# A change to a kernel

A Trainium2 kernel in raw Bass. Each change is traced through the code before it is run; then its result is given, and at the end why.

## The inputs

From the reference program:

~~~python
D_MODEL = 1024
BATCH = 1
SEQ = 256
DEPTH = 2
HEAD_DIM = 64
FOX_HEADS = 4
NSA_HEADS = 6
NSA_KV_HEADS = 2
DSA_HEADS = 6
MIX_WIDTH = (FOX_HEADS + NSA_HEADS + DSA_HEADS) * HEAD_DIM
ROPE_THETA = 10000.0
Q_BLOCK = 128
NSA_Q_BLOCK = 64
CMP_LEN = 32
CMP_STRIDE = 16
CMP_HIDDEN = 2 * HEAD_DIM
SEL_BLOCK = 64
SEL_TOPN = 16
WINDOW = 512
IDX_HEADS = 4
IDX_DIM = 64
DSA_TOPK = 256
N_EXPERTS = 64
N_GROUPS = 8
TOPK_GROUPS = 4
MOE_TOPK = 8
EXPERT_DIM = 256
SHARED_DIM = 256
ROUTED_SCALE = 2.5
MOE_BLOCK = 256
ALPHA = (2 * DEPTH) ** 0.25
BETA = (8 * DEPTH) ** -0.25
LN_EPS = 1e-5
NEG = -1e30
FORCE = 1e6
N_IN = sum(width for _, width in SEGMENTS)
kernel_name = 'hybrid_fox_nsa_dsa_moe_deepnorm'
_drawn_inputs = setup_inputs
def setup_inputs(seed: int = 0) -> dict:
    key = jax.random.key(seed)
    ks = jax.random.split(key, 24)
    def nrm(k, shape, scale):
        return jax.random.normal(k, shape, jnp.float32) * scale
    L = DEPTH
    return {
        'x': nrm(ks[0], (BATCH, SEQ, D_MODEL), 1.0),
        'w_in': nrm(ks[1], (L, D_MODEL, N_IN), D_MODEL ** -0.5),
        'fox_forget_bias': 3.0 + nrm(ks[2], (L, FOX_HEADS), 0.5),
        'cmp_pos_k': nrm(ks[3], (L, CMP_LEN, HEAD_DIM), 0.1),
        'cmp_w1_k': nrm(ks[4], (L, CMP_LEN * HEAD_DIM, CMP_HIDDEN), (CMP_LEN * HEAD_DIM) ** -0.5),
        'cmp_w2_k': nrm(ks[5], (L, CMP_HIDDEN, HEAD_DIM), CMP_HIDDEN ** -0.5),
        'cmp_pos_v': nrm(ks[6], (L, CMP_LEN, HEAD_DIM), 0.1),
        'cmp_w1_v': nrm(ks[7], (L, CMP_LEN * HEAD_DIM, CMP_HIDDEN), (CMP_LEN * HEAD_DIM) ** -0.5),
        'cmp_w2_v': nrm(ks[8], (L, CMP_HIDDEN, HEAD_DIM), CMP_HIDDEN ** -0.5),
        'w_out': nrm(ks[9], (L, MIX_WIDTH, D_MODEL), MIX_WIDTH ** -0.5 * BETA),
        'ln1_g': 1.0 + nrm(ks[10], (L, D_MODEL), 0.01),
        'ln1_b': nrm(ks[11], (L, D_MODEL), 0.01),
        'w_router': nrm(ks[12], (L, D_MODEL, N_EXPERTS), D_MODEL ** -0.5),
        'b_router': nrm(ks[13], (L, N_EXPERTS), 0.01),
        'w_gate': nrm(ks[14], (L, N_EXPERTS, D_MODEL, EXPERT_DIM), D_MODEL ** -0.5),
        'w_up': nrm(ks[15], (L, N_EXPERTS, D_MODEL, EXPERT_DIM), D_MODEL ** -0.5),
        'w_down': nrm(ks[16], (L, N_EXPERTS, EXPERT_DIM, D_MODEL), EXPERT_DIM ** -0.5 * BETA),
        'ws_gate': nrm(ks[17], (L, D_MODEL, SHARED_DIM), D_MODEL ** -0.5),
        'ws_up': nrm(ks[18], (L, D_MODEL, SHARED_DIM), D_MODEL ** -0.5),
        'ws_down': nrm(ks[19], (L, SHARED_DIM, D_MODEL), SHARED_DIM ** -0.5 * BETA),
        'ln2_g': 1.0 + nrm(ks[20], (L, D_MODEL), 0.01),
        'ln2_b': nrm(ks[21], (L, D_MODEL), 0.01),
    }
def setup_inputs(seed=0):
    import zlib
    import numpy as np
    out = dict(_drawn_inputs(seed))
    spreads = {}
    factors = {'cmp_pos_k': 4.265}
    for name, (base, spread) in spreads.items():
        noise = np.random.default_rng([zlib.crc32(name.encode()), seed]).standard_normal(out[name].shape)
        drawn = base * np.exp(spread * noise) if base else spread * noise
        out[name] = jnp.asarray(drawn.astype(out[name].dtype))
    for name, factor in factors.items():
        out[name] = (out[name] * factor).astype(out[name].dtype)
    return out
~~~

## The kernel

This version passes the check below. Parts that the changes do not touch are left out, as marked.

~~~python
import numpy as np
import concourse.bass as bass
from concourse import mybir
from contextlib import ExitStack
F32 = mybir.dt.float32
F32R = mybir.dt.float32r
BF16 = mybir.dt.bfloat16
I32 = mybir.dt.int32
ALU = mybir.AluOpType
ACT = mybir.ActivationFunctionType
AX = mybir.AxisListType.X
P = 128
DEPTH, D, T = 2, 1024, 256
TT = T // P
KD = D // P
HD = 64
FOX, NSA, GRP, DSA, IDX = 4, 6, 2, 6, 4
REP = NSA // GRP
SCALE = HD ** -0.5
PIECE = 256
N_IN_PIECES, N_OUT_PIECES = 11, 4
CROWS = 32
RING = 5
STREAM = [("in", c) for c in range(7)] + [("cmp", 0), ("cmp", 1)] + [("in", c) for c in range(7, 11)] + [("out", n) for n in range(4)]
CMP_LEN, CMP_STRIDE = 32, 16
NC = (T - CMP_LEN) // CMP_STRIDE + 1
CPAIRS = CMP_LEN // 2
TOPK = min(256, T // 4)
NE, EF = 64, 256
NGRP = 8
MOE_TOPK = 8
PAIRS = NE // 2
SLOTS = 64
ROUNDS = T // SLOTS
EW = KD * 2 * EF + (EF // P) * D
EGU = KD * 2 * EF
ROUTED_SCALE = 2.5
ALPHA = (2 * DEPTH) ** 0.25
LN_EPS = 1e-5
NEG = -1e30
TAKEN = -3.0e38
BIG = 3.0e38
ROPE_PIECES = (0, 1, 7, 8, 9, 10)
TURNED = (0, 1, 3, 4, 5, 7, 8, 9, 10)
TILE_OF = {0: 0, 4: 4, 5: 6, 7: 8, 8: 10, 9: 12, 10: 14}
T_IQ, T_IK, T_DK, T_FQ, T_FK, T_NQ, T_KS, T_DQ, T_KW = 0, 2, 3, 4, 6, 8, 11, 12, 15
V_W, V_D, V_MISC, V_S, V_F = 0, 128, 192, 218, 346
VCOLS = 602
M_F, M_G, M_W = V_MISC, V_MISC + 4, V_MISC + 22
UNITS = ([("fox", 0, 0), ("fox", 1, 1)]
         + [(k, 2 + r, r) for r in range(REP) for k in ("slc", "win")]
         + [("dsa", 5 + i, i) for i in range(3)])
NU = len(UNITS)
TURNS = []
# ... lines 55 to 58 left out
TURN_OF_UNIT = {u: v for v, (k, u) in enumerate(TURNS) if k == "unit"}
class Order:
    def __init__(self, eng, sem):
        self.eng, self.sem, self.n = eng, sem, 0
    def mark(self, ins):
        self.n += 1
        ins.then_inc(self.sem, 1)
    def link(self, ins):
        self.mark(ins)
        self.eng.wait_ge(self.sem, self.n)
    def settle(self):
        if self.n:
            self.eng.wait_ge(self.sem, self.n)
    def restart(self):
        self.settle()
        self.eng.sem_clear(self.sem)
        self.n = 0
def build(nc, x, pieces, rows, small, moe_w, ws, router, lnw, consts, out, dbg=None):
    ctx = ExitStack()
    with ctx:
        at = [(nc.sbuf_base + 63) // 64 * 64]
        def place(name, shape, dt=F32, where=None):
            size = int(np.prod(shape[1:])) * (2 if dt == BF16 else 4)
            size = (size + 31) // 32 * 32
            start = at[0] if where is None else where[0]
            t = nc.alloc_sbuf_tensor_at(name, shape, dt, offset=start)
            if where is None:
                at[0] += size
            else:
                where[0] += size
            return t
        ex = [place(f"expert_weights{s}", [P, 2, EW]) for s in range(2)]
        ring_at = at[0]
        piece = [place(f"piece{s}", [P, KD, PIECE]) for s in range(RING)]
        moe_at, ring_end = [ring_at], at[0]
        x_sb = place("x_sb", [P, TT, D])
        xT = place("xT", [P, KD, T])
# ... lines 96 to 138 left out
        assert at[0] <= nc.sbuf_usable_end
        cmask_f = place("cmask_f", [P, P], where=[ring_at])
        wsh = place("shared_weights", [P, EW], where=[shared_at])
        lnp = place("ln_rows", [P, 2, D], where=[ln_at])
        ra = [route_at]
        wr = place("router_w", [P, KD, NE], where=ra)
        rt = place("route", [P, 5, TT, NE], where=[ln_at + 4 * 2 * D + 0])
        xs = [place(f"x_part{j}", [P, TT, D], BF16, where=moe_at) for j in range(3)]
        xgT = [place(f"gathered{s}", [P, KD, P], F32, where=moe_at) for s in range(2)]
        y_hi = place("y_hi", [P, D], F32R, where=moe_at)
        y_lo = place("y_lo", [P, D], F32R, where=moe_at)
        rest = place("x_rest", [P, TT, D], F32, where=[moe_at[0] - 8 * D])
        hot = [place(f"hot{s}", [P, TT, P], BF16, where=moe_at) for s in range(2)]
        hotT = [place(f"hotT{s}", [P, T], F32R, where=moe_at) for s in range(2)]
        h_sb = place("h_sb", [P, EF], F32, where=moe_at)
        hT = place("hT", [P, EF // P, P], F32, where=moe_at)
        sig = place("sig", [P, EF], F32, where=moe_at)
        assert moe_at[0] <= ring_end
        gw2 = place("gate_weights", [P, TT, NE, 3], BF16, where=ra)
        gwr = place("gate_rest", [P, NE], F32, where=ra)
        gslot = place("gate_slot", [P, 2], F32, where=ra)
        flag = place("overflow", [1, 1], I32, where=ra)
        rsm = place("route_small", [P, 24], F32, where=ra)
        assert ra[0] <= route_at + 4 * 2 * CPAIRS * CROWS + 4 * PIECE, ra[0] - route_at
        shT = place("shared_hT", [P, 2, T], F32, where=[ring_at + 6 * TT * D])
        shS = place("shared_sig", [P, 2, T], F32, where=[ring_at + 6 * TT * D + 4 * D])
        psum = ctx.enter_context(nc.psum_tensor("psum", [P, 8, 512], F32))
        bank = [psum[:, b, :] for b in range(8)]
        names = []
        def sem(name):
            s = ctx.enter_context(nc.semaphore(name))
            names.append(s)
            return s
        once = ctx.enter_context(nc.semaphore("constants_loaded"))
        stored = ctx.enter_context(nc.semaphore("output_stored"))
        piece_ld = [sem(f"piece_loaded{s}") for s in range(RING)]
        gu_ld = [sem(f"gate_up_loaded{s}") for s in range(2)]
        dn_ld = [sem(f"down_loaded{s}") for s in range(2)]
        small_ld, ln_ld, ws_ld, wr_ld = sem("smalls_loaded"), sem("ln_rows_loaded"), sem("shared_loaded"), sem("router_loaded")
        xt_ps, xt_sb = sem("x_transposed"), sem("xT_ready")
        proj = sem("projected")
        out_dve, out_act = sem("projection_rotated"), sem("projection_copied")
        hq_dve, hq_act = sem("rotated_heads"), sem("plain_heads")
        turned, turned_out = sem("heads_transposed"), sem("heads_in_sbuf")
        dots, dots_out = sem("index_dots"), sem("index_relu")
        dots_free = sem("index_relu_used")
        dmask_ready = sem("dsa_mask_ready")
        misc_rd, gate_exp, gates_ready = sem("misc_ready"), sem("gate_exp"), sem("gates_ready")
        fabs, fln, lf_ready, cum, c_ready = sem("fox_abs"), sem("fox_ln"), sem("fox_log_forget"), sem("fox_cumsum"), sem("fox_rows_ready")
# ... lines 188 to 197 left out
        logits, lg_exp, sel_ready, ranks, routed_ready = sem("router_logits"), sem("router_exp"), sem("selected"), sem("ranks"), sem("routes_ready")
        sh_ps, sh_exp, sh_h, sh_dn = sem("shared_gate_up"), sem("shared_exp"), sem("shared_h"), sem("shared_down")
        dve_own, act_own, pool_own = sem("vector_order"), sem("scalar_order"), sem("pool_order")
        class Sweep:
            def __init__(self, tag):
                self.hot, self.gat, self.xg, self.hotT = sem(tag + "hot_ready"), sem(tag + "gathered"), sem(tag + "gathered_sb"), sem(tag + "hotT_ready")
                self.gu, self.ex, self.h = sem(tag + "gate_up"), sem(tag + "sigmoid"), sem(tag + "h_ready")
                self.ht_ps, self.ht = sem(tag + "h_transposed"), sem(tag + "hT_ready")
                self.dn, self.yh, self.yl, self.sc = sem(tag + "down"), sem(tag + "y_hi_ready"), sem(tag + "y_lo_ready"), sem(tag + "added_back")
        main, over = Sweep("main_"), Sweep("over_")
        over_ld = sem("over_loaded")
        def ps_proj(c, t):
            return bank[(2 * c + t) % 4][:, 0:PIECE]
        def proj_out(c):
            if c in ROPE_PIECES:
                return out_dve, 2 * ROPE_PIECES.index(c) + 1
            if c in (4, 5):
                return hq_ready(c)
            return out_act, 2 * [2, 3, 6].index(c) + 1
        def hq_ready(c):
            if c in ROPE_PIECES:
                return hq_dve, 2 * ROPE_PIECES.index(c) + 1
            return hq_act, 2 * [3, 4, 5].index(c) + 1
        with nc.Block() as block:
            @block.sync
            def _(sp):
                for dst, src in ((x_sb[:, :, :], x.rearrange("b (t p) d -> p (b t) d", p=P)),
                                 (ident[:, :], consts["ident"]), (cmask_f[:, :], consts["cmask"]),
                                 (upper[:, :, :], consts["upper"]),
                                 (rope_cs[:, :, :, :], consts["rope"]), (misc_c[:, :], consts["misc"]),
                                 (ones[:, :], consts["ones"])):
                    sp.dma_start(dst, src).then_inc(once, 16)
                sp.wait_ge(once, 16 * 7)
            @block.vector
            def _(dve):
                dve.wait_ge(once, 16 * 7)
                nc.vector.tensor_copy(identb[:, :], ident[:, :])
                for a in range(2):
                    nc.vector.tensor_copy(cmask[:, a, :], cmask_f[:, :])
        with nc.Fori(0, DEPTH) as layer:
            def of(t):
                return t[bass.ds(layer, 1)]
            with nc.Block() as block:
                @block.sync
                def _(sp):
                    sp.dma_start(smalls[:, :], of(small).rearrange("l p c -> p (l c)")).then_inc(small_ld, 16)
                    sp.dma_start(biases[:, :], of(rows)[0].partition_broadcast(P)).then_inc(small_ld, 16)
                    def load_piece(n):
                        if n >= RING:
                            what, m = STREAM[n - RING]
                            if what == "in":
                                sp.wait_ge(proj, 2 * m + 2)
                            else:
                                sp.wait_ge(hid, 1)
                        sp.dma_start(piece[n % RING][:, :, :],
                                     of(pieces)[0, n].rearrange("p (k c) -> p k c", k=KD)).then_inc(piece_ld[n % RING], 16)
                    def load_pair(s, which, pair):
                        a, b, ld = ((0, EGU, gu_ld), (EGU, EW, dn_ld))[which]
                        sp.dma_start(ex[s][:, :, a:b],
                                     of(moe_w)[0, bass.ds(pair * 2, 2), :, a:b].rearrange("e p c -> p e c")).then_inc(ld[s], 16)
# ... lines 258 to 266 left out
                    sp.wait_ge(o_sb, 8)
                    sp.dma_start(wsh[:, :], of(ws)[0]).then_inc(ws_ld, 16)
                    sp.dma_start(lnp[:, :, :].rearrange("p a d -> p (a d)"),
                                 of(lnw)[0, 0].partition_broadcast(P)).then_inc(ln_ld, 16)
# ... lines 271 to 292 left out
                def _(pe):
                    def turn_x(first, t, banks):
                        for g in range(2):
                            for j in range(4):
                                mm = pe.transpose(banks[g][:, j * P:(j + 1) * P], x_sb[:, t, (g * 4 + j) * P:(g * 4 + j + 1) * P], ident[:, :])
                            mm.then_inc(xt_ps, 1)
# ... lines 299 to 312 left out
                    def turn_heads(c):
                        for t in range(TT):
                            j = turns.index((c, t))
                            writer, count = hq_ready(c)
                            pe.wait_ge(writer, count + t)
                            if j >= 2:
                                pe.wait_ge(turned_out, j - 1)
                            b, src = bank[4 + j % 2], hq[:, (2 * c + t) % 4, :]
                            for q in range(1 if c == 3 else 2):
                                mm = pe.transpose(b[:, q * P:(q + 1) * P], src[:, q * P:(q + 1) * P], ident[:, :])
                            mm.then_inc(turned, 1)
                    def pair_dots(b0, b1, tq, tk, more=True):
                        for q, (a, w) in enumerate(((0, P), (P, 2 * P))):
                            for h, b in ((0, b0), (1, b1)):
                                r = slice(h * HD, (h + 1) * HD)
                                mm = pe.matmul(b[:, a:a + w], qkT[r, tq, q * P:(q + 1) * P], qkT[r, tk, 0:w],
                                               start=(q == 0), stop=not more, skip_group_check=True)
                        return mm
                    def index_dots(i):
                        if i == 0:
                            pe.wait_ge(turned_out, 4)
                        else:
                            pe.wait_ge(dots_out, 2 * i)
                        pair_dots(bank[6], bank[7], T_IQ + i, T_IK, more=False).then_inc(dots, 1)
                    def fox_rows():
                        pe.wait_ge(lf_ready, 1)
                        pe.wait_ge(dots_out, 4)
                        for h in range(FOX):
                            for t in range(TT):
                                lf = fz[:, 3, t * 4 + h:t * 4 + h + 1].broadcast_to([P, 32])
                                mm = pe.matmul(bank[6][h * 32:(h + 1) * 32, 0:T], lf, upper[:, t, :], start=(t == 0), stop=(t == TT - 1))
                        mm.then_inc(cum, 1)
# ... lines 345 to 358 left out
                    def cmp_turn():
                        pe.wait_ge(gelu_ready, 1)
                        pe.transpose(bank[6][:, 256:256 + 2 * CROWS], hgelu[:, 2, :], ident[0:2 * CROWS, 0:2 * CROWS]).then_inc(hg_ps, 1)
                    def cmp_kv():
                        pe.wait_ge(hg_sb, 1)
                        pe.wait_ge(small_ld, 32)
                        for g in range(GRP):
                            pe.matmul(bank[6][g * HD:(g + 1) * HD, 0:NC], smalls[:, 0:HD], hgT[:, g * NC:(g + 1) * NC], start=True, stop=True)
                        for g in range(GRP):
                            mm = pe.matmul(bank[6][0:NC, 64 + g * HD:64 + (g + 1) * HD], hgT[:, CROWS + g * NC:CROWS + (g + 1) * NC], smalls[:, HD:2 * HD], start=True, stop=True)
                        mm.then_inc(kv_ps, 1)
                    def cmp_scores():
                        pe.wait_ge(kv_sb, 2)
                        pe.wait_ge(turned_out, 2 * TURNED.index(8) + 2)
                        for t in range(TT):
                            for r in range(REP):
                                for g in range(GRP):
                                    rows_ = slice(g * HD, (g + 1) * HD)
                                    c0 = (t * REP + r) * 16
                                    mm = pe.matmul(bank[6 + g][:, c0:c0 + NC], qkT[rows_, T_NQ + r, t * P:(t + 1) * P], kcT[rows_, 0:NC], start=True, stop=True)
                        mm.then_inc(sc_ps, 1)
                    def scores(u):
# ... lines 381 to 392 left out
                        for h, b in ((0, b0), (1, b1)):
                            if kind == "fox":
                                n = 2 * i + h
                                row = slice(n * 32, n * 32 + 1)
                                for q, (a, w) in enumerate(((0, P), (P, 2 * P))):
                                    pe.matmul(b[:, a:a + w], c_rows[row, 0, q * P:(q + 1) * P], ones[row, 0:w], start=False, stop=False, skip_group_check=True)
                                    pe.matmul(b[:, a:a + w], ones[row, 0:P], c_rows[row, 1, 0:w], start=False, stop=False, skip_group_check=True)
                            if kind == "dsa":
                                mm = pe.matmul(b[:, 0:3 * P], identb[:, :], dmask[:, :], start=False, stop=True, skip_group_check=True)
                            else:
                                diag = b[:, 0:4 * P].rearrange("p (a c) -> p a c", a=2)[:, :, 0:P]
                                mm = pe.matmul(diag, identb[:, :], cmask[:, :, :], start=False, stop=True, skip_group_check=True)
                        mm.then_inc(s_ready, 1)
                    def values(kind, h, i):
                        c = {"fox": V_F + (2 * i + h) * HD, "slc": V_S + h * HD, "win": V_W + h * HD, "dsa": V_D}[kind]
                        return slice(c, c + HD)
# ... lines 409 to 425 left out
                    def add_values(v):
                        what, u = TURNS[v]
                        pe.wait_ge(pt_sb, v + 1)
                        if what == "unit":
# ... lines 430 to 436 left out
                            for h in range(2):
                                pe.matmul(ob[h * HD:(h + 1) * HD, 0:T], vbuf[:, 0, values(kind, h, i)], probT[v % 2][:, h, 0:T], start=first, stop=False, skip_group_check=True)
                            for h in range(2):
                                mm = pe.matmul(ob[h * HD:(h + 1) * HD, P:T], vbuf[:, 1, values(kind, h, i)], probT[v % 2][:, h, T:T + P], start=False, stop=last, skip_group_check=True)
                        else:
                            o = 2 + u
                            for g in range(GRP):
                                mm = pe.matmul(bank[6 + o % 2][g * HD:(g + 1) * HD, 0:T], vc_sb[0:NC, g, :],
                                               probT[v % 2][0:NC, :, :].rearrange("p h c -> p (h c)")[:, g * T:(g + 1) * T], start=False, stop=True, skip_group_check=True)
                        mm.then_inc(pv, 1)
                    turn_x(0, 0, (bank[4], bank[5]))
# ... lines 448 to 495 left out
                    def route(t):
                        pe.wait_ge(ln_done, t + 1)
                        pe.wait_ge(ln_done_pool, t + 1)
                        turn_x(4, t, (bank[4 - 2 * t], bank[5 - 2 * t]))
                        pe.wait_ge(xt_sb, 4 + 2 * t + 2)
                        for k in range(KD):
                            mm = pe.matmul(bank[5][:, t * NE:(t + 1) * NE], xT[:, k, t * P:(t + 1) * P], wr[:, k, :], start=(k == 0), stop=(k == KD - 1))
                        mm.then_inc(logits, 1)
                    def shared_gate_up(f, t):
                        for k in range(KD):
                            mm = pe.matmul(bank[6 + f // 2][:, (f % 2) * T + t * P:(f % 2) * T + (t + 1) * P], wsh[:, k * 2 * EF + f * P:k * 2 * EF + (f + 1) * P],
                                           xT[:, k, t * P:(t + 1) * P], start=(k == 0), stop=(k == KD - 1))
                        return mm
                    pe.wait_ge(wr_ld, 16)
                    pe.wait_ge(ws_ld, 16)
                    route(0)
                    for f in range(2):
                        shared_gate_up(f, 0)
                    route(1)
                    for f in range(2):
                        shared_gate_up(f, 1)
                    shared_gate_up(2, 0)
                    shared_gate_up(3, 0)
                    shared_gate_up(2, 1)
                    shared_gate_up(3, 1).then_inc(sh_ps, 1)
                    pe.wait_ge(sel_ready, 1)
                    sel0, sel1 = rt[:, 2, 0, :], rt[:, 2, 1, :]
                    pe.matmul(bank[4][:, 0:NE], upper[:, 0, 0:P], sel0, start=True, stop=True)
                    pe.matmul(bank[4][:, NE:2 * NE], upper[:, 0, P:T], sel0, start=True, stop=False)
                    pe.matmul(bank[4][:, NE:2 * NE], upper[:, 1, P:T], sel1, start=False, stop=True)
                    pe.matmul(bank[4][0:1, 2 * NE:3 * NE], ones[:, 0:1], sel0, start=True, stop=False)
                    pe.matmul(bank[4][0:1, 2 * NE:3 * NE], ones[:, 0:1], sel1, start=False, stop=True).then_inc(ranks, 1)
                    pe.wait_ge(sh_h, 1)
                    for t in range(TT):
                        for c in range(2):
                            for f in range(2):
                                mm = pe.matmul(bank[2 * t + c][:, :], shT[:, f, t * P:(t + 1) * P], wsh[:, EGU + f * D + c * 512:EGU + f * D + (c + 1) * 512],
                                               start=(f == 0), stop=False, skip_group_check=True)
                    mm.then_inc(sh_dn, 1)
                    A, B, C, R = bank[4], bank[5], bank[6], bank[7]
                    R_hot = R[:, 0:P].bitcast(BF16)
                    def gather(sw, par, n, k):
                        pe.wait_ge(sw.hot, k)
                        H = hot[par]
                        for t in range(TT):
                            pe.transpose(R_hot[:, t * P:(t + 1) * P], H[:, t, :], identb[:, :])
                        for t in range(TT):
                            pe.matmul(R[:, P:P + 6], H[:, t, :], gw2[:, t, bass.ds(n * 2, 2), :].rearrange("p e h -> p (e h)"), start=(t == 0), stop=(t == TT - 1))
                        for d in range(KD):
                            o = (A, B)[d // 4][:, (d % 4) * P:(d % 4 + 1) * P]
                            for j in range(3 * TT):
                                mm = pe.matmul(o, xs[j // TT][:, j % TT, d * P:(d + 1) * P], H[:, j % TT, :], start=(j == 0), stop=(j == 3 * TT - 1))
                        mm.then_inc(sw.gat, 1)
                    def gate_up(sw, par, W, k):
                        pe.wait_ge(sw.xg, 2 * k)
                        for d in range(KD):
                            for e in range(2):
                                mm = pe.matmul(C[e * SLOTS:(e + 1) * SLOTS, :], xgT[par][:, d, e * SLOTS:(e + 1) * SLOTS],
                                               W[:, e, d * 2 * EF:(d + 1) * 2 * EF], start=(d == 0), stop=(d == KD - 1))
                        mm.then_inc(sw.gu, 1)
                    def turn_h(sw, k):
                        pe.wait_ge(sw.h, k)
                        for f in range(EF // P):
                            mm = pe.transpose(R[:, T + f * P:T + (f + 1) * P], h_sb[:, f * P:(f + 1) * P], ident[:, :])
                        mm.then_inc(sw.ht_ps, 1)
                    def down(sw, W, k):
                        pe.wait_ge(sw.ht, k)
                        for c in range(2):
                            for f in range(2):
                                for e in range(2):
                                    mm = pe.matmul((A, B)[c][e * SLOTS:(e + 1) * SLOTS, :], hT[:, f, e * SLOTS:(e + 1) * SLOTS],
                                                   W[:, e, EGU + f * D + c * 512:EGU + f * D + (c + 1) * 512], start=(f == 0), stop=(f == 1))
                        mm.then_inc(sw.dn, 1)
                    def add_back(sw, par, k):
                        pe.wait_ge(sw.yl, k)
                        pe.wait_ge(sw.hotT, k)
                        for t in range(TT):
                            for c in range(2):
                                for y in (y_hi, y_lo):
                                    mm = pe.matmul(bank[2 * t + c][:, :], hotT[par][:, t * P:(t + 1) * P], y[:, c * 512:(c + 1) * 512],
                                                   start=False, stop=False, skip_group_check=True)
                        mm.then_inc(sw.sc, 1)
                    def step(s, n, i, first=False, last=False):
                        pe.wait_ge(gu_ld[s], 16 * i + 16)
                        gate_up(main, s, ex[s], n + 1)
                        if not last:
                            if not first:
                                pe.wait_ge(main.yl, n)
                            pe.wait_ge(main.hotT, n + 1)
                            gather(main, 1 - s, n + 1, n + 2)
                        turn_h(main, n + 1)
                        if not first:
                            add_back(main, 1 - s, n)
                        pe.wait_ge(dn_ld[s], 16 * i + 16)
                        if not last:
                            pe.wait_ge(main.xg, 2 * (n + 2))
                        down(main, ex[s], n + 1)
                    pe.wait_ge(split_b, TT)
                    pe.wait_ge(split_c, TT)
                    pe.wait_ge(sh_h, 1)
                    pe.wait_ge(routed_ready, 1)
                    gather(main, 0, 0, 1)
                    step(0, 0, 0, first=True)
                    with pe.Fori(0, PAIRS // 2 - 1) as i:
                        step(1, 2 * i + 1, i)
                        step(0, 2 * i + 2, i + 1)
                    step(1, PAIRS - 1, PAIRS // 2 - 1, last=True)
                    add_back(main, 1, PAIRS)
                    more = pe.value_load(flag[0:1, 0:1], min_val=0, max_val=1)
                    with pe.If(more > 0):
                        pe.nop().then_inc(over.sc, 1)
                        with pe.Fori(0, ROUNDS - 1) as r:
                            with pe.Fori(0, PAIRS) as n:
                                k = r * PAIRS + n + 1
                                gather(over, 0, n, k)
                                pe.wait_ge(over_ld, 16 * k)
                                gate_up(over, 0, ex[0], k)
                                turn_h(over, k)
                                down(over, ex[0], k)
                                add_back(over, 0, k)
                    with pe.Else():
                        pe.nop()
                    pe.nop()
                @block.scalar
                def _(act):
                    own = Order(act, act_own)
                    def copy_xT(first, t, banks):
                        for g in range(2):
                            act.wait_ge(xt_ps, first + 2 * t + g + 1)
                            act.copy(xT[:, 4 * g:4 * g + 4, t * P:(t + 1) * P], banks[g].rearrange("p (k c) -> p k c", k=4)).then_inc(xt_sb, 1)
# ... lines 626 to 664 left out
                    def relu_dots(i):
                        act.wait_ge(dots, i + 1)
                        if i == 1:
                            act.wait_ge(dots_free, 2)
                        for h in range(2):
                            act.activation(rtmp[:, h, :], bank[6 + h][:, 0:3 * P], ACT.Relu).then_inc(dots_out, 1)
                    def misc():
                        own.settle()
                        act.wait_ge(out_act, 2)
                        for t in range(TT):
                            act.activation(gates[:, t, :], vbuf[:, t, M_G:M_G + 18], ACT.Exp, scale=-1.0).then_inc(gate_exp, 1)
                        act.wait_ge(fabs, 1)
                        own.link(act.activation(fz[:, 2, :], fz[:, 1, :], ACT.Exp, scale=-1.0))
                        act.activation(fz[:, 3, :], fz[:, 2, :], ACT.Ln, bias=1.0).then_inc(fln, 1)
                    def fox_rows_out():
                        act.wait_ge(cum, 1)
                        act.wait_ge(dots_free, 4)
                        for j, sign in enumerate((1, -1)):
                            act.activation(c_rows[:, j, :], bank[6][:, 0:T], ACT.Copy, scale=sign / SCALE).then_inc(c_ready, 1)
# ... lines 684 to 711 left out
                    def exps(u):
                        act.wait_ge(m_ready, u + 1)
                        if u >= 2:
                            act.wait_ge(pt_ps, TURN_OF_UNIT[u - 2] + 1)
                        for h in range(2):
                            for q, (a, w) in enumerate(((0, P), (P, 2 * P))):
                                c = 2 * h + q
                                own.mark(act.activation(prob[:, u % 2, h, a:a + w], bank[2 * (u % 2) + h][:, a:a + w], ACT.Exp,
                                                        bias=sm_neg[:, u % 2, c:c + 1], scale=SCALE, accum_out=sm_sum[:, u % 2, c:c + 1]))
                        own.settle()
                        act.nop().then_inc(e_ready, 1)
                    def heads_out(v):
                        what, u = TURNS[v]
                        kind, o, _ = UNITS[u] if what == "unit" else ("cmp", 2 + u, 0)
                        if kind in ("fox", "dsa", "cmp"):
                            act.wait_ge(pv, v + 1)
                            act.copy(xT[:, o, :], bank[6 + o % 2][:, 0:T]).then_inc(o_sb, 1)
# ... lines 729 to 746 left out
                    def deviation(first, t):
                        act.wait_ge(ln_var, first + t + 1)
                        act.activation(ln_s[:, t, 16:17], ln_s[:, t, 15:16], ACT.Sqrt).then_inc(ln_rs, 1)
                    def split_x(t):
                        act.copy(xs[0][:, t, :], x_sb[:, t, :]).then_inc(split_a, 1)
                    def router_out(t):
                        act.wait_ge(logits, t + 1)
                        act.activation(rt[:, 0, t, :], bank[5][:, t * NE:(t + 1) * NE], ACT.Sigmoid).then_inc(lg_exp, 1)
# ... lines 755 to 763 left out
                    for t in range(TT):
                        act.wait_ge(split_rest, t + 1)
                        act.copy(xs[1][:, t, :], rest[:, t, :]).then_inc(split_b, 1)
                    act.wait_ge(sh_ps, 1)
                    act.activation(shS[:, :, :].rearrange("p f c -> p (f c)"), bank[6], ACT.Sigmoid).then_inc(sh_exp, 1)
                    A, B, C = bank[4], bank[5], bank[6]
                    def sigmoid(sw, k):
                        act.wait_ge(sw.gu, k)
                        act.activation(sig[:, :], C[:, 0:EF], ACT.Sigmoid).then_inc(sw.ex, 1)
                    def read_gathered(sw, par, k):
                        act.wait_ge(sw.gat, k)
                        act.copy(xgT[par][:, 0:4, :], A[:, :].rearrange("p (k c) -> p k c", k=4)).then_inc(sw.xg, 1)
                    def y_high(sw, par, k):
                        act.wait_ge(sw.dn, k)
                        act.wait_ge(sw.hotT, k)
                        for c in range(2):
                            act.activation(y_hi[:, c * 512:(c + 1) * 512], (A, B)[c][:, :], ACT.Copy, scale=gslot[:, par:par + 1]).then_inc(sw.yh, 1)
                    def step(s, n, last=False):
                        sigmoid(main, n + 1)
                        if not last:
                            read_gathered(main, 1 - s, n + 2)
                        y_high(main, s, n + 1)
                    act.wait_ge(sh_h, 1)
                    read_gathered(main, 0, 1)
                    step(0, 0)
                    with act.Fori(0, PAIRS // 2 - 1) as i:
                        step(1, 2 * i + 1)
                        step(0, 2 * i + 2)
                    step(1, PAIRS - 1, last=True)
                    more = act.value_load(flag[0:1, 0:1], min_val=0, max_val=1)
                    with act.If(more > 0):
# ... lines 795 to 805 left out
                def _(pool):
                    own = Order(pool, pool_own)
                    G = nc.gpsimd
                    G.memset(blkT[:, :, :, GRP * NC:CROWS].rearrange("p a i c -> p (a i) c"), 0.0).then_inc(pad_ready, 1)
                    def scale_half(first):
                        for t in range(TT):
                            pool.wait_ge(ln_half, first + t + 1)
                            pool.wait_ge(ln_ld, 16 * (2 if first else 1))
                            xx = x_sb[:, t, 512:D]
                            own.link(G.tensor_tensor(xx, xx, lnp[:, 0, 512:D], ALU.mult))
                            G.tensor_tensor(xx, xx, lnp[:, 1, 512:D], ALU.add).then_inc(ln_done_pool, 1)
# ... lines 817 to 825 left out
                def _(dve):
                    own = Order(dve, dve_own)
                    V = nc.vector
# ... lines 829 to 863 left out
                    def index_sum(i):
                        for h in range(2):
                            n = 2 * i + h
                            dve.wait_ge(dots_out, n + 1)
                            for t, (a, w) in enumerate(((0, P), (P, 2 * P))):
                                wt = w_idx[:, t, n:n + 1]
                                if n == 0:
                                    own.mark(V.tensor_scalar(score[:, a:a + w], rtmp[:, h, a:a + w], wt, None, ALU.mult))
                                else:
                                    own.mark(V.scalar_tensor_tensor(score[:, a:a + w], rtmp[:, h, a:a + w], wt, score[:, a:a + w], ALU.mult, ALU.add))
                            own.settle()
                            dve.nop().then_inc(dots_free, 1)
# ... lines 876 to 889 left out
                    def blocks(kv):
                        dve.wait_ge(turned_out, 4 if kv == 0 else 6)
                        dve.wait_ge(small_ld, 32)
                        pe_row = smalls[:, 2 * HD + kv * CPAIRS:2 * HD + (kv + 1) * CPAIRS]
                        for i in range(CPAIRS):
                            blk = blkT[:, kv, i, 0:GRP * NC].rearrange("p (g c) -> p g c", g=GRP)
                            src = cmpT[:, kv, :, 2 * i:2 * i + CMP_STRIDE * (NC - 1) + 1:CMP_STRIDE]
                            own.mark(V.tensor_scalar(blk, src, pe_row[:, i:i + 1], None, ALU.add))
                        own.settle()
                        dve.nop().then_inc(blk_ready, 1)
# ... lines 900 to 907 left out
                    def maxima(u):
                        dve.wait_ge(s_ready, u + 1)
                        m = sm_max[:, u % 2, :].rearrange("p (h q) -> p q h", h=2)
                        b = psum[:, 2 * (u % 2):2 * (u % 2) + 2, :]
                        for q, (a, w) in enumerate(((0, P), (P, 2 * P))):
                            own.mark(V.tensor_reduce(m[:, q], b[:, :, a:a + w], AX, ALU.max))
                        own.settle()
                        V.tensor_scalar(sm_neg[:, u % 2, :], sm_max[:, u % 2, :], -SCALE, None, ALU.mult).then_inc(m_ready, 1)
# ... lines 916 to 959 left out
                    def cmp_norm():
                        dve.wait_ge(sc_exp, 1)
                        own.link(V.tensor_reduce(pcs[:, 1, :].rearrange("p (t h) -> p t h", t=TT), pc[:, :, :, 0:NC], AX, ALU.add))
                        own.link(V.reciprocal(pcs[:, 2, :], pcs[:, 1, :]))
                        for t in range(TT):
                            w = pcs[:, 2, t * heads:(t + 1) * heads]
                            wv = w.rearrange("p (r g) -> p r g", r=REP)
                            own.link(V.scalar_tensor_tensor(wv, wv, anyvis[:, t:t + 1], gv[:, 0, :, :, t], ALU.mult, ALU.mult))
                            own.mark(V.tensor_tensor(pc[:, t, :, 0:NC], pc[:, t, :, 0:NC], w.unsqueeze(2).broadcast_to([P, heads, NC]), ALU.mult))
                        own.settle()
                        dve.nop().then_inc(pc_ready, 1)
# ... lines 971 to 1020 left out
                        own.link(V.tensor_scalar(rk[:, t, 16:24], gm, -NEG, NEG, ALU.mult, ALU.add))
                        sbg = sb[:, t, :].rearrange("p (g c) -> p g c", g=NGRP)
                        gmb = gm.unsqueeze(2).broadcast_to([P, NGRP, 8])
                        own.link(V.tensor_tensor(sbg, sbg, gmb, ALU.mult))
                        own.link(V.tensor_tensor(sbg, sbg, rk[:, t, 16:24].unsqueeze(2).broadcast_to([P, NGRP, 8]), ALU.add))
                        own.link(V.max(tk, sb[:, t, :]))
                        own.link(V.match_replace(sb[:, t, :], tk, sb[:, t, :], TAKEN))
                        own.link(V.tensor_scalar(sl[:, t, :], sb[:, t, :], -2.0e38, None, ALU.is_le))
                    own.link(V.tensor_tensor(gw, sg, sl, ALU.mult))
                    dve.nop().then_inc(sel_ready, 1)
                    own.link(V.tensor_reduce(rsm[:, 0:TT], gw, AX, ALU.add))
                    own.link(V.reciprocal(rsm[:, 2:2 + TT], rsm[:, 0:TT]))
                    for t in range(TT):
                        own.link(V.tensor_scalar(gw[:, t, :], gw[:, t, :], rsm[:, 2 + t:3 + t], ROUTED_SCALE, ALU.mult, ALU.mult))
                        own.link(V.tensor_copy(gw2[:, t, :, 0], gw[:, t, :]))
                        own.link(V.tensor_tensor(gwr[:, :], gw[:, t, :], gw2[:, t, :, 0], ALU.subtract))
                        own.link(V.tensor_copy(gw2[:, t, :, 1], gwr[:, :]))
                        own.link(V.tensor_tensor(gw2[:, t, :, 2], gwr[:, :], gw2[:, t, :, 1], ALU.subtract))
                    dve.wait_ge(ranks, 1)
                    own.link(V.tensor_copy(rk, bank[4][:, 0:TT * NE].rearrange("p (t e) -> p t e", t=TT)))
                    own.link(V.tensor_reduce(rsm[0:1, 8:9], bank[4][0:1, 2 * NE:3 * NE], AX, ALU.max))
                    own.link(V.tensor_scalar(flag[0:1, 0:1], rsm[0:1, 8:9], float(SLOTS) + 0.5, None, ALU.is_gt))
                    dve.nop().then_inc(routed_ready, 1)
                    dve.wait_ge(sh_exp, 1)
                    flat = "p f c -> p (f c)"
                    s_all = shS[:, :, :].rearrange(flat)
                    own.link(V.tensor_tensor(s_all, s_all, bank[6], ALU.mult))
                    V.tensor_tensor(shT[:, :, :].rearrange(flat), s_all, bank[7], ALU.mult).then_inc(sh_h, 1)
                    dve.wait_ge(sh_h, 1)
                    A, B, C, R = bank[4], bank[5], bank[6], bank[7]
                    R_hot = R[:, 0:P].bitcast(BF16)
                    def one_hot(sw, par, n):
                        for t in range(TT):
                            for e in range(2):
                                ins = V.tensor_scalar(hot[par][:, t, e * SLOTS:(e + 1) * SLOTS], iota1,
                                                      rk[:, t, bass.ds(n * 2 + e, 1)], sl[:, t, bass.ds(n * 2 + e, 1)], ALU.is_equal, ALU.mult)
                                own.mark(ins)
                        own.settle()
                        dve.nop().then_inc(sw.hot, 1)
                    def read_gathered(sw, par, k):
                        dve.wait_ge(sw.gat, k)
                        V.tensor_copy(xgT[par][:, 4:8, :], B[:, :].rearrange("p (k c) -> p k c", k=4)).then_inc(sw.xg, 1)
                    def read_hotT(sw, par):
                        own.mark(V.tensor_copy(hotT[par][:, :], R_hot))
                        for e in range(2):
                            rows_ = slice(e * SLOTS, (e + 1) * SLOTS)
                            own.mark(V.tensor_reduce(gslot[rows_, par:par + 1], R[rows_, P + 3 * e:P + 3 * e + 3], AX, ALU.add))
                        own.settle()
                        dve.nop().then_inc(sw.hotT, 1)
                    def silu(sw, k):
                        dve.wait_ge(sw.ex, k)
                        own.link(V.tensor_tensor(sig[:, :], sig[:, :], C[:, 0:EF], ALU.mult))
                        V.tensor_tensor(h_sb[:, :], sig[:, :], C[:, EF:2 * EF], ALU.mult).then_inc(sw.h, 1)
                    def read_hT(sw, k):
                        dve.wait_ge(sw.ht_ps, k)
                        V.tensor_copy(hT[:, :, :].rearrange("p f c -> p (f c)"), R[:, T:T + EF]).then_inc(sw.ht, 1)
                    def y_low(sw, par, k):
                        for c in range(2):
                            dve.wait_ge(sw.yh, 2 * k + (c - 1))
                            own.mark(V.scalar_tensor_tensor(y_lo[:, c * 512:(c + 1) * 512], (A, B)[c][:, :], gslot[:, par:par + 1],
                                                            y_hi[:, c * 512:(c + 1) * 512].bitcast(F32), ALU.mult, ALU.subtract))
                        own.settle()
                        dve.nop().then_inc(sw.yl, 1)
                    def step(s, n, first=False, last=False):
                        if not last:
                            one_hot(main, 1 - s, n + 1)
                        silu(main, n + 1)
                        if not last:
                            read_gathered(main, 1 - s, n + 2)
                        read_hT(main, n + 1)
                        if not last:
                            if not first:
                                dve.wait_ge(main.sc, n)
                            read_hotT(main, 1 - s)
                        y_low(main, s, n + 1)
                        own.restart()
                    own.restart()
                    one_hot(main, 0, 0)
                    read_gathered(main, 0, 1)
                    read_hotT(main, 0)
                    step(0, 0, first=True)
                    with dve.Fori(0, PAIRS // 2 - 1) as i:
                        step(1, 2 * i + 1)
                        step(0, 2 * i + 2)
                    step(1, PAIRS - 1, last=True)
                    dve.wait_ge(main.sc, PAIRS)
                    own.restart()
                    more = dve.value_load(flag[0:1, 0:1], min_val=0, max_val=1)
                    with dve.If(more > 0):
                        with dve.Fori(0, ROUNDS - 1) as r:
                            own.link(V.tensor_scalar(rk, rk, float(SLOTS), None, ALU.subtract))
                            own.restart()
                            with dve.Fori(0, PAIRS) as n:
                                k = r * PAIRS + n + 1
                                dve.wait_ge(over.sc, k)
                                one_hot(over, 0, n)
                                read_gathered(over, 0, k)
                                read_hotT(over, 0)
                                silu(over, k)
                                read_hT(over, k)
                                y_low(over, 0, k)
                                own.restart()
# ... lines 1123 to 1132 left out
            def _(sp):
                sp.dma_start(out.rearrange("b (t p) d -> p (b t) d", p=P), x_sb[:, :, :]).then_inc(stored, 16)
                sp.wait_ge(stored, 16)
# ... lines 1136 to 1165 left out
    def head(name, h):
        return at[name][h * HD:(h + 1) * HD]
# ... lines 1168 to 1179 left out
def lay_out(inputs):
    g = {k: np.asarray(v) for k, v in inputs.items()}
    L = DEPTH
    def by_partition(w):
        return w.reshape(L, -1, P, w.shape[-1]).transpose(0, 2, 1, 3)
# ... lines 1185 to 1197 left out
    def pos(name):
        return g[name].reshape(L, CPAIRS, P).transpose(0, 2, 1)
# ... lines 1200 to 1202 left out
    def expert(gate, up, down):
        n = gate.shape[0]
        o = np.empty((n, P, EW), np.float32)
        gu = o[:, :, :EGU].reshape(n, P, KD, 2, EF)
        gu[:, :, :, 0] = gate.reshape(n, KD, P, EF).transpose(0, 2, 1, 3)
        gu[:, :, :, 1] = up.reshape(n, KD, P, EF).transpose(0, 2, 1, 3)
        o[:, :, :EGU] = gu.reshape(n, P, EGU)
        o[:, :, EGU:] = down.reshape(n, EF // P, P, D).transpose(0, 2, 1, 3).reshape(n, P, -1)
        return o
    moe = expert(g["w_gate"].reshape(L * NE, D, EF), g["w_up"].reshape(L * NE, D, EF), g["w_down"].reshape(L * NE, EF, D))
# ... lines 1213 to 1217 left out
def kernel(**inputs):
    import concourse.bacc as _bacc
    from concourse.bass_utils import run_bass_kernel_spmd as _run
    nc = _bacc.Bacc("TRN2", target_bir_lowering=False, num_devices=1)
    arrays, args = {}, {}
    for name, a in {**lay_out(inputs), **{"const_" + k: v for k, v in shape_constants().items()}}.items():
        a = np.ascontiguousarray(a)
        arrays[f"in_{name}"] = a
        args[name] = nc.dram_tensor(f"in_{name}", a.shape, mybir.dt.from_np(a.dtype), kind="ExternalInput").ap()
    out = nc.dram_tensor("out_0", (1, T, D), F32, kind="ExternalOutput").ap()
# ... lines 1228 to 1232 left out
~~~

## The check

Each version is built for the chip and then run in the instruction-level simulator with its race detector on. The run must end, and the outputs must be finite and agree with the reference within bounds. A version can fail by a data race, a semaphore race, a deadlock, NaN or inf, wrong values, a read of memory that it has not written, or a refusal by the build. The simulator fills memory that was never written with NaN and refuses most reads of bytes that still belong to an earlier tile. The race detector takes semaphore waits and drains, with what follows from them, as order. Queue order serves between TensorE's matmuls and transposes, except in the row-tile case below; on another engine it does not order a compute instruction's write after an earlier compute instruction's read, whatever the distance. It also counts as data races, when nothing orders them, two engines on one PSUM bank and 32-partition quadrant, reads included; two matmuls from different row tiles of one tiling mode into one bank and quadrant; and two Pool instructions in which different Q7 cores both read or both write the same 16 partitions, the cores being counted from each operand's start partition. A wait on an engine's compute instruction covers its earlier compute instructions. Most reads of SBUF or PSUM bytes last written under another tensor's name are refused, padding included.

## Change 1, to the kernel above

~~~diff
--- before.py
+++ after.py
@@ -517,7 +517,6 @@
                     shared_gate_up(2, 0)
                     shared_gate_up(3, 0)
                     shared_gate_up(2, 1)
-                    shared_gate_up(3, 1).then_inc(sh_ps, 1)
                     pe.wait_ge(sel_ready, 1)
                     sel0, sel1 = rt[:, 2, 0, :], rt[:, 2, 1, :]
                     pe.matmul(bank[4][:, 0:NE], upper[:, 0, 0:P], sel0, start=True, stop=True)
@@ -525,13 +524,7 @@
                     pe.matmul(bank[4][:, NE:2 * NE], upper[:, 1, P:T], sel1, start=False, stop=True)
                     pe.matmul(bank[4][0:1, 2 * NE:3 * NE], ones[:, 0:1], sel0, start=True, stop=False)
                     pe.matmul(bank[4][0:1, 2 * NE:3 * NE], ones[:, 0:1], sel1, start=False, stop=True).then_inc(ranks, 1)
-                    pe.wait_ge(sh_h, 1)
-                    for t in range(TT):
-                        for c in range(2):
-                            for f in range(2):
-                                mm = pe.matmul(bank[2 * t + c][:, :], shT[:, f, t * P:(t + 1) * P], wsh[:, EGU + f * D + c * 512:EGU + f * D + (c + 1) * 512],
-                                               start=(f == 0), stop=False, skip_group_check=True)
-                    mm.then_inc(sh_dn, 1)
+                    shared_gate_up(3, 1).then_inc(sh_ps, 1)
                     A, B, C, R = bank[4], bank[5], bank[6], bank[7]
                     R_hot = R[:, 0:P].bitcast(BF16)
                     def gather(sw, par, n, k):
@@ -595,6 +588,12 @@
                     pe.wait_ge(sh_h, 1)
                     pe.wait_ge(routed_ready, 1)
                     gather(main, 0, 0, 1)
+                    for t in range(TT):
+                        for c in range(2):
+                            for f in range(2):
+                                mm = pe.matmul(bank[2 * t + c][:, :], shT[:, f, t * P:(t + 1) * P], wsh[:, EGU + f * D + c * 512:EGU + f * D + (c + 1) * 512],
+                                               start=(f == 0), stop=False, skip_group_check=True)
+                    mm.then_inc(sh_dn, 1)
                     step(0, 0, 0, first=True)
                     with pe.Fori(0, PAIRS // 2 - 1) as i:
                         step(1, 2 * i + 1, i)
@@ -1041,12 +1040,6 @@
                     own.link(V.tensor_reduce(rsm[0:1, 8:9], bank[4][0:1, 2 * NE:3 * NE], AX, ALU.max))
                     own.link(V.tensor_scalar(flag[0:1, 0:1], rsm[0:1, 8:9], float(SLOTS) + 0.5, None, ALU.is_gt))
                     dve.nop().then_inc(routed_ready, 1)
-                    dve.wait_ge(sh_exp, 1)
-                    flat = "p f c -> p (f c)"
-                    s_all = shS[:, :, :].rearrange(flat)
-                    own.link(V.tensor_tensor(s_all, s_all, bank[6], ALU.mult))
-                    V.tensor_tensor(shT[:, :, :].rearrange(flat), s_all, bank[7], ALU.mult).then_inc(sh_h, 1)
-                    dve.wait_ge(sh_h, 1)
                     A, B, C, R = bank[4], bank[5], bank[6], bank[7]
                     R_hot = R[:, 0:P].bitcast(BF16)
                     def one_hot(sw, par, n):
@@ -1096,6 +1089,11 @@
                         own.restart()
                     own.restart()
                     one_hot(main, 0, 0)
+                    dve.wait_ge(sh_exp, 1)
+                    flat = "p f c -> p (f c)"
+                    s_all = shS[:, :, :].rearrange(flat)
+                    own.link(V.tensor_tensor(s_all, s_all, bank[6], ALU.mult))
+                    V.tensor_tensor(shT[:, :, :].rearrange(flat), s_all, bank[7], ALU.mult).then_inc(sh_h, 1)
                     read_gathered(main, 0, 1)
                     read_hotT(main, 0)
                     step(0, 0, first=True)
~~~

### Trace

1. The hunks, in order.
   - PE, hunk 1: `shared_gate_up(3, 1).then_inc(sh_ps, 1)` leaves its place before the wait on `sel_ready` (bank 7, `wsh`, `xT`).
   - PE, hunk 2: that call reappears after the `ranks` matmuls. `pe.wait_ge(sh_h, 1)` and the eight shared down matmuls (banks 0 to 3, `shT`, `wsh`, `sh_dn`) leave.
   - PE, hunk 3: the eight matmuls reappear between `gather(main, 0, 0, 1)` and `step(0, 0, 0, first=True)`.
   - DVE, hunk 4: the `sh_exp` wait, the two products (`shS`, `shT`, banks 6 and 7), the `sh_h` increment and `dve.wait_ge(sh_h, 1)` leave.
   - DVE, hunk 5: the products reappear after `one_hot(main, 0, 0)`, without the wait on `sh_h`.

2. Hunks 1 and 2, a cycle? DVE raises `sel_ready`, then waits on `ranks`. PE waits on `sel_ready`, issues the rank matmuls, then the gate-up group that raises `sh_ps`. ACT turns `sh_ps` into `sh_exp`, which DVE awaits only after `routed_ready` and `hot`. PE then needs `sh_h`, `routed_ready` and `hot` = 1, all raised without `gat`. The printed waits form no cycle.

3. Does the late gate-up group collide on PSUM? It writes bank 7, columns 384 to 511. DVE meanwhile reads bank 4 for `rk` and `rsm`. ACT reads bank 6 only after `sh_ps`, and DVE reads bank 7 only after `sh_exp`. No shared bank and quadrant is open.

4. Does `gather` overwrite gate-up results too early? It transposes into bank 7 columns 0 to 127 and writes banks 4 and 5. `pe.wait_ge(sh_h, 1)` before it covers DVE's reads of banks 6 and 7; `routed_ready` follows the bank 4 reads, each of which was linked.

5. DVE counts: `own.restart()` gives n = 0, `one_hot` marks 4 and settles at 4, and the product link waits for 5. The second product raises only `sh_h`. `read_hotT` marks 6, 7 and 8 and settles at 8. The next restart waits before clearing, so the counts hold.

6. Waits lost with the removed blocks: PE's first `sh_h` wait has a twin before `gather`, so `shT` is written before its moved reads. DVE's own `sh_h` wait preceded `read_gathered`; now `dve.wait_ge(sw.gat, k)` supplies that order, since `gat` follows PE's wait on `sh_h`.

7. Which bytes hold `shT`? `where=[ring_at + 6 * TT * D]` is ring_at + 12288, and it takes 2·256·4 = 2048 bytes: 12288 to 14335. The three `xs` parts take 2·1024·2 = 4096 bytes each from ring_at, 12288 in all. `xgT[0]` therefore starts at 12288 and takes 8·128·4 = 4096 bytes; `xgT[1]` starts at 16384, where `shS` lies.

8. Can anyone write `xgT[0]` while the moved matmuls read `shT`? ACT runs `act.wait_ge(sh_h, 1)`, then `read_gathered(main, 0, 1)`: `act.wait_ge(sw.gat, k)` with k = 1, then a copy into `xgT[par][:, 0:4, :]`. Elements 0 to 511 are bytes 12288 to 14335, exactly all of `shT`.
   - Before the change the eight matmuls preceded `gather`, so `gat` = 1 covered their reads, as MATMULs complete in order.
   - After it, `mm.then_inc(sw.gat, 1)` is on the last gather matmul and the `shT` reads come after it.
   - The printed ACT code between `sh_h` and the copy has no wait on `sh_dn`. Nothing after `gat` = 1 holds ACT, and PE waits for nothing before its reads. The pair is unordered on every schedule.

9. Could it show as something else first? Eight matmuls of 512 columns follow `gat`, so the copy probably lands among them. Later reads would find `shT` bytes last written as `xgT[0]`, a possible refusal, or wrong sums. But the copy itself already conflicts with an earlier matmul's read.

10. The other aliases: DVE writes `xgT[0][:, 4:8, :]`, bytes 14336 to 16383, past `shT`. `xgT[1]` over `shS` is written only after `gat` = 2, behind `sh_h`. `hot[0]` starts at 12288 + 8192 + 8192 = 28672, clear of both. Banks 0 to 3 get their shared sums in queue order before the first `add_back` (in the step with n = 1), so accumulation is unaffected. No printed line waits on `sh_dn`, so nothing there orders the printed ACT copy.

11. Weighing: semaphore counts, PSUM banks and progress hold. The fault is ACT's first write of `xgT[0]` against TensorE's reads of `shT` in the same 2048 bytes. It is unordered whatever the timing; the wrong-name read depends on which access lands first. The forecast is a data race in SBUF.

Verdict before the run: it fails with a data race (chance of passing: 4 in 100).

### Result

The version read memory that it had not written, or went out of bounds.

~~~text
RuntimeError: Attempt to read data for sbuf tensor shared_hT_120 (id: 77) accessed memory that's potentially conflicting with
  - gathered0_103 (line 84, 
~~~

## Trying a fix

Steps 8 and 9 found this: the refused `shared_hT_120` read is a moved matmul's, and `gathered0_103` is `xgT[0]`, which ACT copied over it; the message is cut at `line 84,`. ACT must wait on `sh_dn`; moving the matmuls back would undo the change.

~~~diff
--- before.py
+++ after.py
@@ -784,4 +784,5 @@
                         y_high(main, s, n + 1)
                     act.wait_ge(sh_h, 1)
+                    act.wait_ge(sh_dn, 1)
                     read_gathered(main, 0, 1)
                     step(0, 0)
~~~

The count `sh_dn` = 1 comes from the last of the eight matmuls, so ACT's copy now follows every `shT` read. PE waits for nothing from ACT between `gather` and that increment, so no cycle arises. DVE's half starts at byte 14336, past `shT`. The remaining risk is a left-out waiter on `sh_dn` or a reuse of the `wsh` bytes that relied on the old order; that is a small one. Chance of passing: 89 in 100.

The patched version passed the check.

The pass confirms that `act.wait_ge(sh_dn, 1)` answers the refusal; the patched version was not run on a chip, and which access the message refused is not shown further. It is a cure: `sh_dn` is raised by the last matmul that reads `shT`. The cost is the overlap of ACT's first `xgT[0]` copy with those matmuls, while DVE's half stays free. Giving `shared_hT` other bytes in its `place` line would be another way, if those bytes are free.

## Why change 1 failed

A semaphore covers only the reads issued up to the instruction that raises it. In the first kernel the eight down matmuls preceded `gather(main, 0, 0, 1)`, so `gat` = 1 covered their reads of `shT`. Moved behind it, they need a count raised by the last of them or by something ordered after it before bytes 12288 to 14335 may be overwritten, and `sh_dn` is such a count.

On a chip the copy could overwrite operands still to be read, giving wrong shared-expert sums: the engines are ordered only by semaphores, as the Trainium skill's architecture overview says. Not run.

The trace in hindsight. The forecast class was wrong; the cause was found. Steps 7 and 8 have the bytes, the copy and the lost order right, and the patched version, which adds only that order, bears them out.

Step 9 went wrong. It said later reads "would find `shT` bytes last written as `xgT[0]`, a possible refusal", then set this aside because "the copy itself already conflicts with an earlier matmul's read". That assumed, without a check, that the race would be reported before the refusal. The result shows the refusal as what ended the run; whether a race report would also have come is not known.

The printed code also allowed the refusal. `gat` is raised before any of the eight matmuls, ACT needs only one copy of 512 elements, and PE has eight matmuls of 512 columns to stream. The first of them, for `t` = 0, reads `shT[:, f, 0:P]`, and the copy may land before that read. Step 11 repeated the ranking by certainty of the missing order.

To carry over. When reads of a tensor placed over another are moved past the semaphore that admitted the other's writer, compare byte ranges. If the writer can land before the first of those reads, allow for a refusal of that read under the old name, not only a race.
